# A change to a kernel

A Trainium2 kernel in Tile. Each change is traced through the code before it is run; then its result is given, and at the end why.

## The inputs

From the reference program:

~~~python
D_MODEL = 2048
BATCH = 1
SEQ = 256
DEPTH = 2
N_A_LAYERS = DEPTH // 2
N_B_LAYERS = DEPTH - N_A_LAYERS
CHUNK = 128
A_WIDTH = D_MODEL
A_GROUPS = 8
A_GROUP_DIM = A_WIDTH // A_GROUPS
HEAD_DIM = 64
N_Q_HEADS = D_MODEL // HEAD_DIM
N_KV_HEADS = 4
Q_PER_KV = N_Q_HEADS // N_KV_HEADS
WINDOW = 128
ROPE_THETA = 10000.0
D_FF = 4 * D_MODEL
LN_EPS = 1e-5
DEEPNORM_ALPHA = (2.0 * DEPTH) ** 0.25
DEEPNORM_BETA = (8.0 * DEPTH) ** -0.25
kernel_name = "yoco_sgu_swa_sink_deepnorm_trunk"
_drawn_inputs = setup_inputs
def setup_inputs(seed: int = 0) -> dict:
    key = jax.random.key(seed)
    ks = jax.random.split(key, 20)
    f32 = jnp.float32
    def nrm(k, shape, scale):
        return jax.random.normal(k, shape, f32) * scale
    x = jax.random.normal(ks[0], (BATCH, SEQ, D_MODEL), f32)
    a_w_in = nrm(ks[1], (N_A_LAYERS, D_MODEL, 2 * A_WIDTH), D_MODEL ** -0.5)
    a_b_in = nrm(ks[2], (N_A_LAYERS, 2 * A_WIDTH), 0.02)
    a_ln_v_g = 1.0 + nrm(ks[3], (N_A_LAYERS, A_WIDTH), 0.02)
    a_ln_v_b = nrm(ks[4], (N_A_LAYERS, A_WIDTH), 0.02)
    a_w_s = nrm(ks[5], (N_A_LAYERS, A_GROUPS, CHUNK, CHUNK), CHUNK ** -0.5)
    a_b_s = 1.0 + nrm(ks[6], (N_A_LAYERS, A_GROUPS, CHUNK), 0.1)
    a_w_out = nrm(ks[7], (N_A_LAYERS, A_WIDTH, D_MODEL), DEEPNORM_BETA * A_WIDTH ** -0.5)
    w_k = nrm(ks[8], (D_MODEL, N_KV_HEADS * HEAD_DIM), D_MODEL ** -0.5)
    w_v = nrm(ks[9], (D_MODEL, N_KV_HEADS * HEAD_DIM), DEEPNORM_BETA * D_MODEL ** -0.5)
    kv_w = jnp.concatenate([w_k, w_v], axis=-1)
    kv_b = nrm(ks[10], (2 * N_KV_HEADS * HEAD_DIM,), 0.02)
    b_w_q = nrm(ks[11], (N_B_LAYERS, D_MODEL, N_Q_HEADS * HEAD_DIM), D_MODEL ** -0.5)
    b_b_q = nrm(ks[12], (N_B_LAYERS, N_Q_HEADS * HEAD_DIM), 0.02)
    b_sinks = nrm(ks[13], (N_B_LAYERS, N_Q_HEADS), 1.0)
    b_w_o = nrm(ks[14], (N_B_LAYERS, N_Q_HEADS * HEAD_DIM, D_MODEL),
                DEEPNORM_BETA * (N_Q_HEADS * HEAD_DIM) ** -0.5)
    mlp_w_up = nrm(ks[15], (DEPTH, D_MODEL, D_FF), DEEPNORM_BETA * D_MODEL ** -0.5)
    mlp_w_down = nrm(ks[16], (DEPTH, D_FF, D_MODEL), DEEPNORM_BETA * D_FF ** -0.5)
    ln_g = 1.0 + nrm(ks[17], (DEPTH, 2, D_MODEL), 0.02)
    ln_b = nrm(ks[18], (DEPTH, 2, D_MODEL), 0.02)
    return {"x": x, "a_w_in": a_w_in, "a_b_in": a_b_in, "a_ln_v_g": a_ln_v_g,
            "a_ln_v_b": a_ln_v_b, "a_w_s": a_w_s, "a_b_s": a_b_s, "a_w_out": a_w_out,
            "kv_w": kv_w, "kv_b": kv_b, "b_w_q": b_w_q, "b_b_q": b_b_q,
            "b_sinks": b_sinks, "b_w_o": b_w_o, "mlp_w_up": mlp_w_up,
            "mlp_w_down": mlp_w_down, "ln_g": ln_g, "ln_b": ln_b}
def setup_inputs(seed=0):
    import zlib
    import numpy as np
    out = dict(_drawn_inputs(seed))
    spreads = {}
    factors = {'a_b_in': 8.0,
     'a_ln_v_g': 31.234,
     'a_ln_v_b': 31.882,
     'kv_b': 7.821,
     'b_b_q': 64.0,
     'b_sinks': 8.0,
     'a_b_s': 3.63,
     'b_w_q': 2.919}
    for name, (base, spread) in spreads.items():
        noise = np.random.default_rng([zlib.crc32(name.encode()), seed]).standard_normal(out[name].shape)
        drawn = base * np.exp(spread * noise) if base else spread * noise
        out[name] = __import__('jax').numpy.asarray(drawn.astype(out[name].dtype))
    for name, factor in factors.items():
        out[name] = (out[name] * factor).astype(out[name].dtype)
    return out
~~~

## The kernel

This version passes the check below. Parts that the changes do not touch are left out, as marked.

~~~python
from contextlib import ExitStack
from functools import partial
import numpy as np
import concourse.bass as bass
import concourse.tile as tile
from concourse import mybir
from concourse._compat import with_exitstack
from concourse.masks import make_identity
F32 = mybir.dt.float32
F32R = mybir.dt.float32r
AF = mybir.ActivationFunctionType
ALU = mybir.AluOpType
AX = mybir.AxisListType
P = 128
S = 256
NT = S // P
D = 2048
NK = D // P
DFF = 4 * D
CHUNKS = ((1024, 1),) * 6 + ((2048, 0),)
HD = 64
NQH = D // HD
NKV = 4
QPK = NQH // NKV
NG = 8
ALPHA = 4.0 ** 0.25
EPS = 1e-5
NEG = -3.0e38
TILE = 1024
RAW = 4
SLOTS = 5
EXTRA_SLOTS = 4
STATIONARY = (0, 5, 4, 7, 6, 2, 3)
HELD = (0, 1, 2, 4)
POOL_EVERY = 2
SCORES = (3, 5, 7)
FLIPS = (7, 9, 11)
VALUES = (9, 11, 13)
TAIL_LEAD = 6
TAIL_TURNS = (11, 12, 13, 13)
HEAD_LEAD = 8
HEAD_TURNS = (5, 7, 7, 8)
KV_TURNS = (4, 5, 6, 7)
class Weights:
    def __init__(self, tc, pool, wide, tiles, homes, operands):
        self.tc, self.nc, self.pool, self.wide = tc, tc.nc, pool, wide
        self.tiles, self.homes, self.operands = tiles, homes, operands
        self.others, self.by_pool = [], ()
        self.later = []
        self.borrowed, self.borrowed_from = [], 0
        self.raw, self.parts, self.held = {}, {}, []
        self.n_raw = self.n_split = self.n_used = 0
        self.free = {"w": SLOTS, "extra": 0}
        self.free_raw = {"w": RAW, "wide": 4}
        self.pair = None
        self.extra, self.extra_end = None, 0
        self.in_order = False
    def lend(self, pool, end):
        self.extra, self.extra_end = pool, end
        self.free["extra"] = EXTRA_SLOTS
    def borrow(self, tile, first):
        self.borrowed, self.borrowed_from = [(tile[:, i, 0], tile[:, i, 1]) for i in range(4)], first
    def _place(self, n):
        if n >= self.borrowed_from and self.borrowed:
            return "borrowed", *self.borrowed.pop(0)
        for kind, pool, bufs in (("extra", self.extra, EXTRA_SLOTS), ("w", self.pool, SLOTS)):
            left = self.extra_end - n
            if self.free[kind] and (0 < left <= EXTRA_SLOTS or left > 2 * EXTRA_SLOTS
                                    if kind == "extra" else not 0 < left <= EXTRA_SLOTS):
                self.free[kind] -= 1
                return kind, *(pool.tile([P, TILE], F32R, tag=f"w_{part}", bufs=bufs, name=f"w_{part}")
                               for part in ("hi", "lo"))
        return None
    def ahead(self, n_split=None):
        nc = self.nc
        n_split = len(self.operands) if n_split is None else n_split
        while self.n_split < min(n_split, len(self.operands)):
            place = self._place(self.n_split)
            if place is None:
                break
            kind, hi, lo = place
            at, plus, ended = self.operands[self.n_split]
            self.load(max(at, plus or 0) + 1)
            raw = self.raw[at]
            if plus is not None:
                nc.vector.tensor_tensor(out=raw, in0=raw, in1=self.raw[plus], op=ALU.add)
            for s in self.pieces(self.n_split):
                nc.scalar.copy(out=hi[:, s], in_=raw[:, s])
                engine = nc.gpsimd if self.n_split in self.by_pool else nc.vector
                sub = engine.tensor_tensor(out=lo[:, s], in0=raw[:, s], in1=hi[:, s].bitcast(F32),
                                           op=ALU.subtract)
                if self.in_order:
                    self.tc.keep_in_program_order(sub)
            for n in ended:
                self.raw.pop(n)
                self.free_raw[self.homes[n]] += 1
            self.parts[self.n_split] = (hi, lo, kind)
            self.n_split += 1
    def pieces(self, n):
        return [slice(0, TILE // 2), slice(TILE // 2, TILE)] if n == 0 else [slice(0, TILE)]
    def load(self, n):
        while self.n_raw < min(n, len(self.tiles)):
            home = self.homes[self.n_raw]
            if not self.free_raw[home]:
                break
            if home == "wide" and self.pair is None and self.free_raw[home] < 2:
                break
            self.free_raw[home] -= 1
            if home == "w":
                raw = self.pool.tile([P, TILE], F32, tag="w_raw", bufs=RAW, name="w_raw")
            elif self.pair is None:
                self.pair = self.wide.tile([P, 2, TILE], F32, tag="wide", name="w_wide")
                raw = self.pair[:, 0]
            else:
                raw, self.pair = self.pair[:, 1], None
            for s in self.pieces(self.n_raw):
                self.dma(raw[:, s], self.tiles[self.n_raw][:, s])
            self.raw[self.n_raw] = raw
            self.n_raw += 1
            if self.others:
                self.dma(*self.others.pop(0))
    def dma(self, out, in_):
        self.tc.keep_in_program_order(self.nc.sync.dma_start(out=out, in_=in_))
    def get(self, ahead=None):
        n = self.n_used
        self.n_used += 1
        self.ahead(None if ahead is None else n + 1 + ahead)
        self.load(len(self.tiles))
        for stages in self.later:
            stages.pop(0)()
        self.later[:] = [stages for stages in self.later if stages]
        hi, lo, kind = self.parts.pop(n)
        self.held.append(kind)
        return hi, lo
    def release(self):
        kind = self.held.pop(0)
        if kind != "borrowed":
            self.free[kind] += 1
@with_exitstack
def trunk(ctx: ExitStack, tc: tile.TileContext, t, out):
    nc = tc.nc
    const = ctx.enter_context(tc.tile_pool(name="const", bufs=1))
    wpool = ctx.enter_context(tc.tile_pool(name="wpool", bufs=1))
    big = ctx.enter_context(tc.tile_pool(name="big", bufs=1))
    bc = ctx.enter_context(tc.tile_pool(name="bc", bufs=2))
    work = ctx.enter_context(tc.tile_pool(name="work", bufs=2))
    small = ctx.enter_context(tc.tile_pool(name="small", bufs=2))
    psum = ctx.enter_context(tc.tile_pool(name="psum", bufs=2, space=bass.MemoryType.PSUM))
    tiles, homes, operands = [], [], []
    ends = {}
    def add_tiles(new):
        for w in new:
            tiles.append(w)
            homes.append("w")
            operands.append((len(tiles) - 1, None, (len(tiles) - 1,)))
    def add_strassen(new, home):
        r = len(tiles)
        tiles.extend(new)
        homes.extend([home] * 4)
        operands.extend([(r, None, ()), (r, r + 1, ()), (r + 1, r + 2, (r + 1,)), (r + 2, None, ()),
                         (r, r + 2, (r + 2,)), (r + 3, None, ()), (r, r + 3, (r, r + 3))])
    def tiles_of(name):
        w = t[name]
        return [w[i] for i in range(w.shape[0])]
    for name in ("win_v", "win_u", "wout", "mlp0", "kv", "wq", "wo", "mlp1"):
        if name.startswith("mlp"):
            up, down = tiles_of("up" + name[3:]), tiles_of("down" + name[3:])
            for width, rounds in CHUNKS:
                n_up, n_down = width * D // (P * TILE), width // 256
                add_tiles(up[:n_up])
                del up[:n_up]
                for n in range(rounds):
                    for g in range(width // 512):
                        add_strassen(down[:4], ("w", "wide")[g % 2])
                        del down[:4]
                for n in range(2 * rounds, 4):
                    add_tiles(down[:n_down])
                    del down[:n_down]
        else:
            some = tiles_of(name)
            if name == "wo":
                some = some[0:6] + some[8:14] + some[6:8] + some[14:]
            add_tiles(some)
        ends[name] = len(operands)
    weights = Weights(tc, wpool, bc, tiles, homes, operands)
    weights.by_pool = range(ends["kv"] + 4, ends["wq"], POOL_EVERY)
    ident = const.tile([P, P], F32, name="ident")
    make_identity(nc, ident)
    half = const.tile([P, 1], F32, name="half")
    nc.gpsimd.memset(half, -0.5)
    warm = const.tile([P, 1], F32, name="warm")
    nc.scalar.activation(out=warm, in_=half, func=AF.Gelu)
    zeros = work.tile([P, 512], F32, tag="part", name="zeros")
    nc.vector.memset(zeros, 0.0)
    for n in range(2):
        ps = psum.tile([P, 512], F32, tag="aux", name="ps_w")
        nc.tensor.matmul(out=ps, lhsT=zeros[:, 0:P], rhs=zeros, start=True, stop=True)
    def load_wide(name):
        c = bc.tile([P, D], F32, tag="wide", name=f"b_{name}")
        for s in (slice(0, D // 2), slice(D // 2, D)):
            weights.others.append((c[:, s], t[name][:, s].partition_broadcast(P)))
        return c
    def split(dst_hi, dst_lo, src):
        nc.scalar.copy(out=dst_hi, in_=src)
        nc.vector.tensor_tensor(out=dst_lo, in0=src, in1=dst_hi.bitcast(F32), op=ALU.subtract)
    def by_halves(x):
        return lambda k, part, tok: x[:, k, part * S + tok * P:part * S + (tok + 1) * P]
    def by_pairs(x):
        return lambda k, part, tok: x[:, k // 2, part, k % 2 * NT + tok, :]
    def row_steps(stat, apart=False, nk=NK):
        if apart:
            ps = [psum.tile([P, 512], F32, tag="mm", name="ps_r") for tok in range(NT)]
        else:
            both = psum.tile([P, NT, 512], F32, tag="mm", name="ps_r")
            ps = [both[:, tok, :] for tok in range(NT)]
        def step(i, tok, hi, lo):
            for j in range(2):
                k = 2 * i + j
                wh, wl = hi[:, j * 512:(j + 1) * 512], lo[:, j * 512:(j + 1) * 512]
                xh, xl = (stat(k, part, tok) for part in range(2))
                first, last = k == 0, k == nk - 1
                nc.tensor.matmul(out=ps[tok], lhsT=xh, rhs=wh, start=first, stop=False)
                nc.tensor.matmul(out=ps[tok], lhsT=xh, rhs=wl, start=False, stop=False)
                nc.tensor.matmul(out=ps[tok], lhsT=xl, rhs=wh, start=False, stop=last)
        return ps, [partial(step, i) for i in range(nk // 2)]
    def rows_product(stat, nk=NK):
        ps, steps = row_steps(stat, nk=nk)
        for i, step in enumerate(steps):
            hi, lo = weights.get()
            for tok in range(NT):
                step(tok, hi, lo)
            weights.release()
        return ps
    def col_steps(stat, merged=False):
        ps = psum.tile([P, 2, 2 * S], F32, tag="mm", name="ps_c")
        def step(i, tok, hi, lo):
            for j in range(4):
                k = 4 * i + j
                for b in range(2):
                    w = slice(j * 256 + b * P, j * 256 + (b + 1) * P)
                    first, last = k == 0, k == NK - 1
                    def high():
                        if tok is not None:
                            part, x = (a.rearrange("p (h t) -> p h t", h=2)[:, :, tok * P:(tok + 1) * P]
                                       for a in (ps[:, b, :], stat[:, k, :]))
                            nc.tensor.matmul(out=part, lhsT=hi[:, w], rhs=x,
                                             start=first and tok == 0, stop=last and tok == 1)
                        elif merged:
                            for h in range(2):
                                nc.tensor.matmul(out=ps[:, b, 0:S], lhsT=hi[:, w],
                                                 rhs=stat[:, k, h * S:(h + 1) * S],
                                                 start=first and h == 0, stop=last and h == 1)
                        else:
                            nc.tensor.matmul(out=ps[:, b, :], lhsT=hi[:, w], rhs=stat[:, k, :],
                                             start=first, stop=last)
                    def low():
                        if tok != 0:
                            nc.tensor.matmul(out=ps[:, b, 0:S], lhsT=lo[:, w], rhs=stat[:, k, 0:S],
                                             start=False, stop=False)
                    for half in ((low, high) if last else (high, low)):
                        half()
        return ps, [partial(step, i) for i in range(NK // 4)]
    def cols_product(stat, fillers=None, merged=False):
        ps, steps = col_steps(stat, merged)
        for i, step in enumerate(steps):
            hi, lo = weights.get()
            step(None, hi, lo)
            weights.release()
            if fillers is not None:
                fillers()
        return ps
    turns = []
    def skewed(steps, lead, done=None, turn_at=()):
        held = []
        for i in range(len(steps) + lead):
# ... lines 276 to 289 left out
    def gather_halves(ps, bias=None):
        part = work.tile([P, 2, S], F32, tag="part", name="part")
        if bias is None:
            nc.scalar.copy(out=part, in_=ps[:, :, S:])
        else:
            for b in range(2):
                nc.scalar.activation(out=part[:, b, :], in_=ps[:, b, S:], func=AF.Identity,
                                     bias=bias[:, b:b + 1])
        full = work.tile([P, 2, S], F32, tag="full", name="full")
        nc.vector.tensor_tensor(out=full, in0=ps[:, :, 0:S], in1=part, op=ALU.add)
        return full
    def stats_tile():
        return small.tile([P, NT, 4, 6], F32, tag="stats", name="stats")
    def moments(stats, tok):
        mv = small.tile([P, 2], F32, tag="mv", bufs=4, name="mv")
        nc.vector.bn_aggr(out=mv, in_=stats[:, tok])
        ve = small.tile([P, 1], F32, tag="ve", bufs=4, name="ve")
        nc.vector.tensor_scalar(out=ve, in0=mv[:, 1:2], scalar1=EPS, scalar2=None, op0=ALU.add)
        rstd = small.tile([P, 1], F32, tag="rstd", bufs=4, name="rstd")
        nc.gpsimd.tensor_tensor(out=rstd, in0=ve, in1=half, op=ALU.pow)
        return mv[:, 0:1], rstd
    def norm_rows(acc, stats, g, b, tok, done):
        mu, rstd = moments(stats, tok)
        shift = small.tile([P, 1], F32, tag="shift", bufs=4, name="shift")
# ... lines 314 to 329 left out
    def norm_transposed(acc, stats, g, b, xT, tok):
        def turn(q):
            pt = psum.tile([P, 4, P], F32, tag="aux", name="pt")
            for k in range(4):
                kk = slice((4 * q + k) * P, (4 * q + k + 1) * P)
                nc.tensor.transpose(out=pt[:, k, :], in_=acc[:, tok, kk], identity=ident)
            kk = slice(4 * q, 4 * q + 4)
            split(xT[:, kk, tok * P:(tok + 1) * P], xT[:, kk, S + tok * P:S + (tok + 1) * P], pt)
        norm_rows(acc, stats, g, b, tok, lambda q: turns.append(partial(turn, q)))
    def residual(acc, ps, n, stats, scale, toks=range(NT)):
        s = slice(n * 512, (n + 1) * 512)
        for tok in toks:
            nc.vector.scalar_tensor_tensor(out=acc[:, tok, s], in0=acc[:, tok, s], scalar=scale,
                                           in1=ps[tok], op0=ALU.mult, op1=ALU.add)
            if stats is not None:
                nc.vector.bn_stats(out=stats[:, tok, n, :], in_=acc[:, tok, s])
    def last_rows(x, stat, stats, scale, norm, norm_turns=True):
        ps, steps = row_steps(by_halves(stat), apart=True)
        def done(tok):
            weights.in_order = True
            residual(x, ps, 3, stats, scale, [tok])
            norm(tok)
        skewed(steps, TAIL_LEAD, done, TAIL_TURNS if norm_turns else ())
    def borrow(tag, first):
        if first < len(operands):
            weights.borrow(big.tile([P, 4, 2, TILE], F32R, tag=tag, name="lent"), first)
    def strassen_round(hT, groups, n, held, first, scale):
        own = {3: (0, 1, ALU.subtract), 5: (0, 0, ALU.add), 6: (1, 0, ALU.add)}
        def evict(o, bank):
            if o in own:
                tok, c, op = own[o]
                a = x[:, tok, (n + c) * 512:(n + c + 1) * 512]
                nc.vector.scalar_tensor_tensor(out=a, in0=a, scalar=scale, in1=bank,
                                               op0=ALU.mult, op1=op)
            elif first:
                nc.scalar.copy(out=held[:, HELD.index(o), :], in_=bank)
            else:
                a = held[:, HELD.index(o), :]
                nc.vector.tensor_tensor(out=a, in0=bank, in1=a, op=ALU.add)
        tiles = [psum.tile([P, 2, 512], F32, tag=tag, name="ps_s")
                 for tag in ("mm", "aux", "aux", "mm")]
        banks = [tiles[o // 2][:, o % 2, :] for o in range(7)]
        for g in range(groups):
            for o, a in enumerate(STATIONARY):
                hi, lo = weights.get()
                for j in range(2):
                    k = 2 * g + j
                    wh, wl = hi[:, j * 512:(j + 1) * 512], lo[:, j * 512:(j + 1) * 512]
                    xh, xl = hT[:, k, 0, a, :], hT[:, k, 1, a, :]
                    start, stop = k == 0, k == 2 * groups - 1
                    nc.tensor.matmul(out=banks[o], lhsT=xh, rhs=wh, start=start, stop=False)
                    nc.tensor.matmul(out=banks[o], lhsT=xh, rhs=wl, start=False, stop=False)
                    nc.tensor.matmul(out=banks[o], lhsT=xl, rhs=wh, start=False, stop=stop)
                weights.release()
                if g == groups - 1:
                    evict(o, banks[o])
        if scale != 1.0:
            a = x[:, 1, (n + 1) * 512:(n + 2) * 512]
            nc.scalar.mul(out=a, in_=a, mul=scale)
    def strassen_end(n, held):
        m1, m5, m7, m6 = (held[:, i, :] for i in range(4))
        (x11, x12), (x21, x22) = ([x[:, tok, (n + c) * 512:(n + c + 1) * 512] for c in range(2)]
                                  for tok in range(NT))
        for out, a, b, op in ((m6, m6, m1, ALU.subtract), (x11, x11, m1, ALU.add),
                              (x21, x21, m6, ALU.subtract), (x21, x21, m7, ALU.add),
                              (m5, m6, m5, ALU.subtract), (x12, x12, m5, ALU.add),
                              (x22, x22, m5, ALU.add), (x22, x22, m7, ALU.subtract)):
            yield partial(nc.vector.tensor_tensor, out=out, in0=a, in1=b, op=op)
    def mlp(x, xT, extra, norm, loads, tags, end):
        stats = stats_tile()
        x_tag, h_tag = tags
        helds, ends = {}, []
        for fc, (width, rounds) in enumerate(CHUNKS):
            last = fc == len(CHUNKS) - 1
            def act(c, ps):
                part = work.tile([P, 2, S], F32, tag="part", name="part")
                nc.scalar.copy(out=part, in_=ps[:, :, S:])
                full = work.tile([P, 2, S], F32, tag="full", name="full")
                def square():
                    nc.vector.tensor_tensor(out=full, in0=ps[:, :, 0:S], in1=part, op=ALU.add)
                    if rounds:
                        nc.scalar.activation(out=full, in_=full, func=AF.Relu)
                        nc.scalar.activation(out=full, in_=full, func=AF.Square)
                    else:
                        nc.vector.scalar_tensor_tensor(out=full, in0=full, scalar=0.0, in1=full,
                                                       op0=ALU.max, op1=ALU.mult)
                def keep():
                    if not rounds:
                        split(hT[:, 2 * c:2 * c + 2, 0:S], hT[:, 2 * c:2 * c + 2, S:], full)
                        return
                    a = full.rearrange("p b (t q) -> p (b t) q", t=NT)
                    b = work.tile([P, 4, P], F32, tag="part", name="sums")
                    nc.vector.tensor_tensor(out=b[:, 0:2], in0=a[:, 0:4:3],
                                            in1=a[:, 1:2].to_broadcast([P, 2, P]), op=ALU.subtract)
                    nc.vector.tensor_tensor(out=b[:, 2], in0=a[:, 0], in1=b[:, 1], op=ALU.add)
                    nc.vector.tensor_tensor(out=b[:, 3], in0=b[:, 2], in1=a[:, 2], op=ALU.subtract)
                    split(hT[:, c, 0, 0:4], hT[:, c, 1, 0:4], a)
                    split(hT[:, c, 0, 4:8], hT[:, c, 1, 4:8], b)
                weights.later.append([square, keep])
            c0 = 0
            if last:
                loads()
            if fc == 0:
                c0 = HEAD_LEAD // 4
                heads = [col_steps(xT) for _ in range(c0)]
                skewed([f for _, steps in heads for f in steps], HEAD_LEAD, turn_at=HEAD_TURNS)
            shape = [P, width // 256, 2, 8, P] if rounds else [P, NK, 2 * S]
            hT = big.tile(shape, F32R, tag=h_tag, name="hT")
            stat = by_pairs(hT) if rounds else by_halves(hT)
            scale = ALPHA if fc == 0 else 1.0
            with tc.manual_schedule(engines={mybir.EngineType.DVE, mybir.EngineType.Activation}):
                if fc == 0:
                    for c in range(c0):
                        act(c, heads[c][0])
                for c in range(c0, width // 256):
                    act(c, cols_product(xT))
                    if ends:
                        ends.pop(0)()
                    if c == 2:
                        weights.in_order = False
                if last:
                    borrow(x_tag, end)
                for n in range(0, 2 * rounds, 2):
                    first = n not in helds
                    if first:
                        helds[n] = extra.tile([P, 4, 512], F32, tag=f"held{n}", name="held")
                    strassen_round(hT, width // 512, n, helds[n], first, scale)
                for n in [n for n in helds if not any(n < 2 * r for _, r in CHUNKS[fc + 1:])]:
                    ends += strassen_end(n, helds.pop(n))
                for n in range(2 * rounds, 3 if last else 4):
                    residual(x, rows_product(stat, width // P), n, stats if last else None, scale)
            if last:
                last_rows(x, hT, stats, scale, partial(norm, stats, hT), end < len(operands))
    cos = const.tile([P, S], F32, name="cos")
    sin = const.tile([P, S], F32, name="sin")
    bk = const.tile([P, 2], F32, name="bk")
    bq = const.tile([P, NK], F32, name="bq")
    bvv = const.tile([P, NKV * HD], F32, name="bvv")
    sink = const.tile([P, NQH], F32, name="sink")
    mask = const.tile([P, 2 * P], F32, name="mask")
# ... lines 470 to 474 left out
    x = big.tile([P, NT, D], F32, tag="xa", name="x")
    xT = big.tile([P, NK, 2 * S], F32R, tag="A", name="xT")
    with tc.tile_pool(name="gating", bufs=1) as gp:
        raw = gp.tile([P, NK, S], F32, tag="uT", name="raw")
# ... lines 479 to 486 left out
        bv = gp.tile([P, NK, S], F32, tag="uT", name="bv").rearrange("p k s -> p (k s)")
# ... lines 488 to 490 left out
        bs = gp.tile([P, NG * P], F32, name="bs")
        wsT = gp.tile([P, NG, P], F32, name="wsT")
        lnv_g = bc.tile([P, D], F32, tag="wide", name="lnv_g")
        lnv_b = bc.tile([P, D], F32, tag="wide", name="lnv_b")
        bu = gp.tile([P, NK], F32, name="bu")
# ... lines 496 to 507 left out
        v = gp.tile([P, NT, D], F32, name="v")
        vstats = stats_tile()
        for n in range(4):
# ... lines 511 to 515 left out
            for tok in range(NT):
                tmp = work.tile([P, 512], F32, tag="part", name="tmp")
# ... lines 518 to 520 left out
        def norm_v():
            for tok in range(NT):
                mu, rstd = moments(vstats, tok)
                for q in range(4):
                    s = slice(q * 512, (q + 1) * 512)
                    nc.vector.scalar_tensor_tensor(out=v[:, tok, s], in0=v[:, tok, s], scalar=mu,
                                                   in1=lnv_g[:, s], op0=ALU.subtract, op1=ALU.mult)
                    nc.vector.scalar_tensor_tensor(out=v[:, tok, s], in0=v[:, tok, s], scalar=rstd,
                                                   in1=lnv_b[:, s], op0=ALU.mult, op1=ALU.add)
        uT = gp.tile([P, NK, S], F32, tag="uT", name="uT")
        yT = big.tile([P, NK, 2 * S], F32R, tag="B", name="yT")
        def gate(g):
            ps = psum.tile([P, 2, NT, P], F32, tag="aux", name="ps_g")
# ... lines 534 to 538 left out
            sg = work.tile([P, 2 * NT, P], F32, tag="part", name="sg")
# ... lines 540 to 542 left out
            y = work.tile([P, 2, S], F32, tag="full", name="y")
# ... lines 544 to 559 left out
    stats = stats_tile()
    g0, b0 = load_wide("ln_g00"), load_wide("ln_b00")
    with tc.tile_pool(name="extra0", bufs=1) as extra:
# ... lines 563 to 567 left out
        kept = []
        def norm(stats, hT, tok):
            kept[2:] = [hT]
            norm_transposed(x, stats, *kept, tok)
# ... lines 572 to 574 left out
    with tc.tile_pool(name="attn", bufs=2) as attn:
        def rope(full, scale):
            swap = attn.tile([P, 2, S], F32, tag="swap", name="swap")
# ... lines 578 to 592 left out
        psk, steps = col_steps(xT)
        psv = psum.tile([P, NT, 512], F32, tag="mm", name="ps_v")
        def v_step(i, tok, hi, lo):
            for j in range(4):
                k = 4 * i + j
                wh, wl = hi[:, j * 256:(j + 1) * 256], lo[:, j * 256:(j + 1) * 256]
                o = psv[:, tok, 0:256]
                xh = xT[:, k, tok * P:(tok + 1) * P]
                xl = xT[:, k, S + tok * P:S + (tok + 1) * P]
                first, last = k == 0, k == NK - 1
                nc.tensor.matmul(out=o, lhsT=xh, rhs=wh, start=first, stop=False)
                nc.tensor.matmul(out=o, lhsT=xh, rhs=wl, start=False, stop=False)
                nc.tensor.matmul(out=o, lhsT=xl, rhs=wh, start=False, stop=last)
        skewed(steps + [partial(v_step, i) for i in range(NK // 4)], HEAD_LEAD, turn_at=KV_TURNS)
        weights.in_order = False
        kr = rope(gather_halves(psk, bk), 1.0)
        kT = attn.tile([P, 2, NKV, S], F32R, bufs=1, name="kT")
# ... lines 610 to 617 left out
        vv = work.tile([P, NT, NKV, HD], F32, tag="full", name="vv")
        nc.vector.tensor_tensor(out=vv.rearrange("p n g d -> p n (g d)"), in0=psv[:, :, 0:256],
                                in1=bvv.unsqueeze(1).to_broadcast([P, NT, NKV * HD]), op=ALU.add)
        vp = attn.tile([P, NT, NKV, 2 * HD], F32R, bufs=1, name="vp")
        split(vp[:, :, :, 0:HD], vp[:, :, :, HD:], vv)
        oT = big.tile([P, NK, 2 * S], F32R, tag="B", name="oT")
        def attention(g, qT):
            units = [(0, 0, 8, 1), (1, 0, 4, 2), (1, 4, 4, 2)]
            st = {}
            def scores(u):
                n, h0, nh, nb = units[u]
                sc = psum.tile([P, 1024], F32, tag="aux", name="sc")
# ... lines 630 to 636 left out
                p = attn.tile([P, nh, w], F32, tag="p", bufs=3, name="p")
# ... lines 638 to 641 left out
                top = small.tile([P, nh], F32, tag="top", bufs=3, name="top")
# ... lines 643 to 645 left out
                es = small.tile([P, nh], F32, tag="es", bufs=3, name="es")
# ... lines 647 to 649 left out
                den = small.tile([P, nh], F32, tag="den", bufs=3, name="den")
# ... lines 651 to 654 left out
                rinv = small.tile([P, nh], F32, tag="rinv", bufs=3, name="rinv")
# ... lines 656 to 660 left out
            def flip(u):
                n, h0, nh, nb = units[u]
                p = st["p", u]
                ps = psum.tile([P, 8, P], F32, tag="aux", name="ps_p")
                for i in range(nh):
                    for b in range(nb):
                        nc.tensor.transpose(out=ps[:, i * nb + b, :], in_=p[:, i, b * P:(b + 1) * P],
                                            identity=ident)
                pT = bc.tile([P, 2, 8, P], F32R, tag="wide", name="pT")
                split(pT[:, 0], pT[:, 1], ps)
                st["pT", u] = pT
            def values(u):
# ... lines 673 to 675 left out
                ps = psum.tile([P, 2, 512], F32, tag="aux", name="ps_o")
# ... lines 677 to 682 left out
                part = work.tile([P, 512], F32, tag="part", name="part_o")
                o = work.tile([P, 512], F32, tag="full", name="o")
# ... lines 685 to 695 left out
        steps = []
        slot = 0
        def do_steps():
            nonlocal slot
            slot += 1
            for at, step in sorted((s for s in steps if s[0] <= slot), key=lambda s: s[0]):
                step()
            steps[:] = [s for s in steps if s[0] > slot]
        for g in range(NKV):
            qT = attn.tile([P, QPK, S], F32R, tag="qT", bufs=1, name="qT")
            for c in range(2):
                ps = cols_product(xT, do_steps, merged=True)
                q = work.tile([P, 2, S], F32, tag="full", name="q")
# ... lines 709 to 721 left out
        stats = stats_tile()
        both = [row_steps(by_halves(oT)) for _ in range(2)]
        for n, tiles in ((0, range(6)), (1, range(6)), (0, range(6, 8)), (1, range(6, 8))):
# ... lines 725 to 733 left out
    extra = ctx.enter_context(tc.tile_pool(name="extra1", bufs=1))
# ... lines 735 to 738 left out
    wide = []
    def norm_out(stats, hT, tok):
        def store(q):
            s = slice(q * 512, (q + 1) * 512)
            nc.sync.dma_start(out=out[tok * P:(tok + 1) * P, s], in_=x[:, tok, s])
        norm_rows(x, stats, *wide, tok, store)
    mlp(x, oT, extra, norm_out, lambda: wide.extend((load_wide("ln_g11"), load_wide("ln_b11"))),
        ("B", "A"), ends["mlp1"])
def row_tiles(w):
    k, n = w.shape
    return w.reshape(k // 256, 2, P, n // 512, 512).transpose(3, 0, 2, 1, 4).reshape(-1, P, TILE)
def col_tiles(w):
    k, n = w.shape
    return w.reshape(k // 512, 4, P, n // 256, 256).transpose(3, 0, 2, 1, 4).reshape(-1, P, TILE)
def strassen_tiles(w):
    b = w.reshape(-1, 2, 2, P, 2, 512).transpose(0, 2, 4, 3, 1, 5).reshape(-1, 4, P, TILE)
    return b[:, [0, 1, 3, 2]].reshape(-1, P, TILE)
def down_tiles(w):
    parts, at = [], 0
    for width, rounds in CHUNKS:
        rows = w[at:at + width]
        at += width
        parts += [strassen_tiles(rows[:, n * 1024:(n + 1) * 1024]) for n in range(rounds)]
        if rounds < 2:
            parts.append(row_tiles(rows[:, rounds * 1024:]))
    return np.concatenate(parts)
def by_partition(v):
    return v.reshape(-1, P).T
def tables():
    f32 = np.float32
    freq = f32(10000.0) ** (-np.arange(0, HD, 2, dtype=f32) / f32(HD))
    ang = np.arange(S, dtype=f32)[:, None] * freq[None, :]
    cos, sin = np.cos(ang).T, np.sin(ang).T
    return np.concatenate([cos] * 4).astype(f32), np.concatenate([-sin, sin] * 2).astype(f32)
def layout(i):
    a = {k: np.asarray(v) for k, v in i.items()}
# ... lines 775 to 797 left out
def kernel(**inputs):
    import concourse.bacc as bacc
    from concourse.bass_utils import run_bass_kernel_spmd
    arrays = layout(inputs)
    nc = bacc.Bacc("TRN2", target_bir_lowering=False, num_devices=1)
    t = {k: nc.dram_tensor(f"in_{k}", v.shape, mybir.dt.from_np(v.dtype), kind="ExternalInput").ap()
         for k, v in arrays.items()}
    out = nc.dram_tensor("out", (S, D), F32, kind="ExternalOutput").ap()
    with tile.TileContext(nc) as tc:
        trunk(tc, t, out)
    r = run_bass_kernel_spmd(nc, [{f"in_{k}": v for k, v in arrays.items()}], core_ids=[0])
    return r.results[0]["out"].reshape(1, S, D)
~~~

## The check

Each version is built for the chip and then run in the instruction-level simulator with its race detector on. The run must end, and the outputs must be finite and agree with the reference within bounds. A version can fail by a data race, a semaphore race, a deadlock, NaN or inf, wrong values, a read of memory that it has not written, or a refusal by the build. The simulator fills memory that was never written with NaN and refuses most reads of bytes that still belong to an earlier tile. Tile gives a tile its slot at its first write; tiles of one tag take their slots in the order in which the code first writes them, while other ready work may be reordered; a deadlock over slots is found when the kernel is built.

## Change 1, to the kernel above

~~~diff
--- before.py
+++ after.py
@@ -30,8 +30,8 @@
 RAW = 4
 SLOTS = 5
 EXTRA_SLOTS = 4
-STATIONARY = (0, 5, 4, 7, 6, 2, 3)
-HELD = (0, 1, 2, 4)
+STATIONARY = (0, 7, 5, 4, 6, 2, 3)
+HELD = (0, 2, 3, 4)
 POOL_EVERY = 2
 SCORES = (3, 5, 7)
 FLIPS = (7, 9, 11)
@@ -41,6 +41,20 @@
 HEAD_LEAD = 8
 HEAD_TURNS = (5, 7, 7, 8)
 KV_TURNS = (4, 5, 6, 7)
+def down_steps(groups, rounds):
+    plain = [("plain", (n, i)) for n in range(2 * rounds, 4) for i in range(2 * groups)]
+    if not rounds:
+        return plain
+    steps = []
+    for part in (range(4), range(4, 7)):
+        steps += [("strassen", (g, o)) for g in range(groups) for o in part]
+    every = -(-len(steps) // len(plain))
+    out = []
+    for i, step in enumerate(steps):
+        out.append(step)
+        if (i + 1) % every == 0 and plain:
+            out.append(plain.pop(0))
+    return out + plain
 class Weights:
     def __init__(self, tc, pool, wide, tiles, homes, operands):
         self.tc, self.nc, self.pool, self.wide = tc, tc.nc, pool, wide
@@ -51,8 +65,8 @@
         self.raw, self.parts, self.held = {}, {}, []
         self.n_raw = self.n_split = self.n_used = 0
         self.free = {"w": SLOTS, "extra": 0}
-        self.free_raw = {"w": RAW, "wide": 4}
-        self.pair = None
+        self.free_raw = RAW
+        self.pairs = []
         self.extra, self.extra_end = None, 0
         self.in_order = False
     def lend(self, pool, end):
@@ -79,40 +93,50 @@
             if place is None:
                 break
             kind, hi, lo = place
-            at, plus, ended = self.operands[self.n_split]
-            self.load(max(at, plus or 0) + 1)
+            at, add, ended = self.operands[self.n_split]
+            self.load(max((at,) + (add or ())) + 1)
             raw = self.raw[at]
-            if plus is not None:
-                nc.vector.tensor_tensor(out=raw, in0=raw, in1=self.raw[plus], op=ALU.add)
             for s in self.pieces(self.n_split):
                 nc.scalar.copy(out=hi[:, s], in_=raw[:, s])
+                if add is not None:
+                    into, plus = (self.raw[n] for n in add)
+                    nc.vector.tensor_tensor(out=into, in0=into, in1=plus, op=ALU.add)
                 engine = nc.gpsimd if self.n_split in self.by_pool else nc.vector
                 sub = engine.tensor_tensor(out=lo[:, s], in0=raw[:, s], in1=hi[:, s].bitcast(F32),
                                            op=ALU.subtract)
                 if self.in_order:
                     self.tc.keep_in_program_order(sub)
             for n in ended:
-                self.raw.pop(n)
-                self.free_raw[self.homes[n]] += 1
+                self.end(n)
             self.parts[self.n_split] = (hi, lo, kind)
             self.n_split += 1
+    def end(self, n):
+        self.raw.pop(n)
+        if self.homes[n] == "w":
+            self.free_raw += 1
+            return
+        for pair in self.pairs:
+            if n in pair[1]:
+                pair[2].append(n)
+        self.pairs = [pair for pair in self.pairs if len(pair[2]) < 2]
     def pieces(self, n):
         return [slice(0, TILE // 2), slice(TILE // 2, TILE)] if n == 0 else [slice(0, TILE)]
     def load(self, n):
         while self.n_raw < min(n, len(self.tiles)):
-            home = self.homes[self.n_raw]
-            if not self.free_raw[home]:
-                break
-            if home == "wide" and self.pair is None and self.free_raw[home] < 2:
-                break
-            self.free_raw[home] -= 1
-            if home == "w":
+            if self.homes[self.n_raw] == "w":
+                if not self.free_raw:
+                    break
+                self.free_raw -= 1
                 raw = self.pool.tile([P, TILE], F32, tag="w_raw", bufs=RAW, name="w_raw")
-            elif self.pair is None:
-                self.pair = self.wide.tile([P, 2, TILE], F32, tag="wide", name="w_wide")
-                raw = self.pair[:, 0]
             else:
-                raw, self.pair = self.pair[:, 1], None
+                if not self.pairs or len(self.pairs[-1][1]) == 2:
+                    if len(self.pairs) == 2:
+                        break
+                    self.pairs.append((self.wide.tile([P, 2, TILE], F32, tag="wide", name="w_wide"),
+                                       [], []))
+                pair, began, _ = self.pairs[-1]
+                raw = pair[:, len(began)]
+                began.append(self.n_raw)
             for s in self.pieces(self.n_raw):
                 self.dma(raw[:, s], self.tiles[self.n_raw][:, s])
             self.raw[self.n_raw] = raw
@@ -153,12 +177,26 @@
             tiles.append(w)
             homes.append("w")
             operands.append((len(tiles) - 1, None, (len(tiles) - 1,)))
-    def add_strassen(new, home):
-        r = len(tiles)
-        tiles.extend(new)
-        homes.extend([home] * 4)
-        operands.extend([(r, None, ()), (r, r + 1, ()), (r + 1, r + 2, (r + 1,)), (r + 2, None, ()),
-                         (r, r + 2, (r + 2,)), (r + 3, None, ()), (r, r + 3, (r, r + 3))])
+    def add_down(width, rounds, down):
+        groups = width // 512
+        at = {}
+        for kind, i in down_steps(groups, rounds):
+            if kind == "plain":
+                add_tiles([down.pop(0)])
+                continue
+            g, o = i
+            for name in {0: ("B11",), 1: ("B22", "B12"), 5: ("B21",)}.get(o, ()):
+                at[g, name] = len(tiles)
+                tiles.append(down.pop(0))
+                homes.append("wide" if name in ("B11", "B12") else "w")
+            b11, b12, b22, b21 = (at.get((g, name)) for name in ("B11", "B12", "B22", "B21"))
+            operands.append([(b11, None, ()),
+                             (b22, (b11, b12), ()),
+                             (b11, (b12, b22), ()),
+                             (b12, (b11, b22), (b12, b22)),
+                             (b11, None, ()),
+                             (b21, (b11, b21), (b21,)),
+                             (b11, None, (b11,))][o])
     def tiles_of(name):
         w = t[name]
         return [w[i] for i in range(w.shape[0])]
@@ -166,16 +204,10 @@
         if name.startswith("mlp"):
             up, down = tiles_of("up" + name[3:]), tiles_of("down" + name[3:])
             for width, rounds in CHUNKS:
-                n_up, n_down = width * D // (P * TILE), width // 256
+                n_up = width * D // (P * TILE)
                 add_tiles(up[:n_up])
                 del up[:n_up]
-                for n in range(rounds):
-                    for g in range(width // 512):
-                        add_strassen(down[:4], ("w", "wide")[g % 2])
-                        del down[:4]
-                for n in range(2 * rounds, 4):
-                    add_tiles(down[:n_down])
-                    del down[:n_down]
+                add_down(width, rounds, down)
         else:
             some = tiles_of(name)
             if name == "wo":
@@ -200,9 +232,13 @@
         for s in (slice(0, D // 2), slice(D // 2, D)):
             weights.others.append((c[:, s], t[name][:, s].partition_broadcast(P)))
         return c
+    def high(dst_hi, src):
+        nc.scalar.copy(out=dst_hi, in_=src)
+    def low(dst_lo, src, dst_hi):
+        nc.vector.tensor_tensor(out=dst_lo, in0=src, in1=dst_hi.bitcast(F32), op=ALU.subtract)
     def split(dst_hi, dst_lo, src):
-        nc.scalar.copy(out=dst_hi, in_=src)
-        nc.vector.tensor_tensor(out=dst_lo, in0=src, in1=dst_hi.bitcast(F32), op=ALU.subtract)
+        high(dst_hi, src)
+        low(dst_lo, src, dst_hi)
     def by_halves(x):
         return lambda k, part, tok: x[:, k, part * S + tok * P:part * S + (tok + 1) * P]
     def by_pairs(x):
@@ -353,8 +389,9 @@
     def borrow(tag, first):
         if first < len(operands):
             weights.borrow(big.tile([P, 4, 2, TILE], F32R, tag=tag, name="lent"), first)
-    def strassen_round(hT, groups, n, held, first, scale):
-        own = {3: (0, 1, ALU.subtract), 5: (0, 0, ALU.add), 6: (1, 0, ALU.add)}
+    def strassen_steps(hT, groups, n, held, first, scale):
+        own = {1: (0, 1, ALU.subtract), 5: (0, 0, ALU.add), 6: (1, 0, ALU.add)}
+        banks = {}
         def evict(o, bank):
             if o in own:
                 tok, c, op = own[o]
@@ -366,26 +403,26 @@
             else:
                 a = held[:, HELD.index(o), :]
                 nc.vector.tensor_tensor(out=a, in0=bank, in1=a, op=ALU.add)
-        tiles = [psum.tile([P, 2, 512], F32, tag=tag, name="ps_s")
-                 for tag in ("mm", "aux", "aux", "mm")]
-        banks = [tiles[o // 2][:, o % 2, :] for o in range(7)]
-        for g in range(groups):
-            for o, a in enumerate(STATIONARY):
-                hi, lo = weights.get()
-                for j in range(2):
-                    k = 2 * g + j
-                    wh, wl = hi[:, j * 512:(j + 1) * 512], lo[:, j * 512:(j + 1) * 512]
-                    xh, xl = hT[:, k, 0, a, :], hT[:, k, 1, a, :]
-                    start, stop = k == 0, k == 2 * groups - 1
-                    nc.tensor.matmul(out=banks[o], lhsT=xh, rhs=wh, start=start, stop=False)
-                    nc.tensor.matmul(out=banks[o], lhsT=xh, rhs=wl, start=False, stop=False)
-                    nc.tensor.matmul(out=banks[o], lhsT=xl, rhs=wh, start=False, stop=stop)
-                weights.release()
-                if g == groups - 1:
-                    evict(o, banks[o])
-        if scale != 1.0:
-            a = x[:, 1, (n + 1) * 512:(n + 2) * 512]
-            nc.scalar.mul(out=a, in_=a, mul=scale)
+            if o == 6 and scale != 1.0:
+                a = x[:, 1, (n + 1) * 512:(n + 2) * 512]
+                nc.scalar.mul(out=a, in_=a, mul=scale)
+        def step(g, o):
+            if o not in banks:
+                two = psum.tile([P, 2, 512], F32, tag="aux", name="ps_s")
+                banks[o], banks[o + 1] = two[:, 0, :], two[:, 1, :]
+            hi, lo = weights.get()
+            for j in range(2):
+                k = 2 * g + j
+                wh, wl = hi[:, j * 512:(j + 1) * 512], lo[:, j * 512:(j + 1) * 512]
+                xh, xl = (hT[:, k, part, STATIONARY[o], :] for part in range(2))
+                start, stop = k == 0, k == 2 * groups - 1
+                nc.tensor.matmul(out=banks[o], lhsT=xh, rhs=wh, start=start, stop=False)
+                nc.tensor.matmul(out=banks[o], lhsT=xh, rhs=wl, start=False, stop=False)
+                nc.tensor.matmul(out=banks[o], lhsT=xl, rhs=wh, start=False, stop=stop)
+            weights.release()
+            if g == groups - 1:
+                evict(o, banks[o])
+        return step
     def strassen_end(n, held):
         m1, m5, m7, m6 = (held[:, i, :] for i in range(4))
         (x11, x12), (x21, x22) = ([x[:, tok, (n + c) * 512:(n + c + 1) * 512] for c in range(2)]
@@ -398,34 +435,41 @@
     def mlp(x, xT, extra, norm, loads, tags, end):
         stats = stats_tile()
         x_tag, h_tag = tags
-        helds, ends = {}, []
+        held, ends = None, []
         for fc, (width, rounds) in enumerate(CHUNKS):
             last = fc == len(CHUNKS) - 1
             def act(c, ps):
                 part = work.tile([P, 2, S], F32, tag="part", name="part")
                 nc.scalar.copy(out=part, in_=ps[:, :, S:])
                 full = work.tile([P, 2, S], F32, tag="full", name="full")
-                def square():
+                def gather():
                     nc.vector.tensor_tensor(out=full, in0=ps[:, :, 0:S], in1=part, op=ALU.add)
-                    if rounds:
-                        nc.scalar.activation(out=full, in_=full, func=AF.Relu)
-                        nc.scalar.activation(out=full, in_=full, func=AF.Square)
-                    else:
+                    if not rounds:
                         nc.vector.scalar_tensor_tensor(out=full, in0=full, scalar=0.0, in1=full,
                                                        op0=ALU.max, op1=ALU.mult)
-                def keep():
-                    if not rounds:
-                        split(hT[:, 2 * c:2 * c + 2, 0:S], hT[:, 2 * c:2 * c + 2, S:], full)
-                        return
-                    a = full.rearrange("p b (t q) -> p (b t) q", t=NT)
+                if not rounds:
+                    hi, lo = (hT[:, 2 * c:2 * c + 2, i * S:(i + 1) * S] for i in range(2))
+                    weights.later.append([gather, partial(high, hi, full), partial(low, lo, full, hi)])
+                    return
+                a = full.rearrange("p b (t q) -> p (b t) q", t=NT)
+                his, los = ([hT[:, c, i, h:h + 4] for h in (0, 4)] for i in range(2))
+                sums = []
+                def square():
+                    nc.scalar.activation(out=full, in_=full, func=AF.Relu)
+                    nc.scalar.activation(out=full, in_=full, func=AF.Square)
+                def add():
                     b = work.tile([P, 4, P], F32, tag="part", name="sums")
                     nc.vector.tensor_tensor(out=b[:, 0:2], in0=a[:, 0:4:3],
                                             in1=a[:, 1:2].to_broadcast([P, 2, P]), op=ALU.subtract)
                     nc.vector.tensor_tensor(out=b[:, 2], in0=a[:, 0], in1=b[:, 1], op=ALU.add)
                     nc.vector.tensor_tensor(out=b[:, 3], in0=b[:, 2], in1=a[:, 2], op=ALU.subtract)
-                    split(hT[:, c, 0, 0:4], hT[:, c, 1, 0:4], a)
-                    split(hT[:, c, 0, 4:8], hT[:, c, 1, 4:8], b)
-                weights.later.append([square, keep])
+                    high(his[0], a)
+                    sums.append(b)
+                def both():
+                    high(his[1], sums[0])
+                    low(los[0], a, his[0])
+                weights.later.append([gather, square, add, both,
+                                      lambda: low(los[1], sums[0], his[1])])
             c0 = 0
             if last:
                 loads()
@@ -449,15 +493,29 @@
                         weights.in_order = False
                 if last:
                     borrow(x_tag, end)
-                for n in range(0, 2 * rounds, 2):
-                    first = n not in helds
+                strassen, rows = None, {}
+                if rounds:
+                    first = held is None
                     if first:
-                        helds[n] = extra.tile([P, 4, 512], F32, tag=f"held{n}", name="held")
-                    strassen_round(hT, width // 512, n, helds[n], first, scale)
-                for n in [n for n in helds if not any(n < 2 * r for _, r in CHUNKS[fc + 1:])]:
-                    ends += strassen_end(n, helds.pop(n))
-                for n in range(2 * rounds, 3 if last else 4):
-                    residual(x, rows_product(stat, width // P), n, stats if last else None, scale)
+                        held = extra.tile([P, 4, 512], F32, name="held")
+                    strassen = strassen_steps(hT, width // 512, 0, held, first, scale)
+                for kind, i in down_steps(width // 512, rounds):
+                    if kind == "strassen":
+                        strassen(*i)
+                        continue
+                    n, i = i
+                    if n == 3 and last:
+                        break
+                    if n not in rows:
+                        rows[n] = row_steps(stat, nk=width // P)
+                    hi, lo = weights.get()
+                    for tok in range(NT):
+                        rows[n][1][i](tok, hi, lo)
+                    weights.release()
+                    if i == width // 256 - 1:
+                        residual(x, rows[n][0], n, stats if last else None, scale)
+                if rounds and not any(r for _, r in CHUNKS[fc + 1:]):
+                    ends += strassen_end(0, held)
             if last:
                 last_rows(x, hT, stats, scale, partial(norm, stats, hT), end < len(operands))
     cos = const.tile([P, S], F32, name="cos")
@@ -750,18 +808,20 @@
 def col_tiles(w):
     k, n = w.shape
     return w.reshape(k // 512, 4, P, n // 256, 256).transpose(3, 0, 2, 1, 4).reshape(-1, P, TILE)
-def strassen_tiles(w):
-    b = w.reshape(-1, 2, 2, P, 2, 512).transpose(0, 2, 4, 3, 1, 5).reshape(-1, 4, P, TILE)
-    return b[:, [0, 1, 3, 2]].reshape(-1, P, TILE)
 def down_tiles(w):
-    parts, at = [], 0
+    out, at = [], 0
     for width, rounds in CHUNKS:
-        rows = w[at:at + width]
+        c = w[at:at + width].reshape(-1, P, 4, 512)
         at += width
-        parts += [strassen_tiles(rows[:, n * 1024:(n + 1) * 1024]) for n in range(rounds)]
-        if rounds < 2:
-            parts.append(row_tiles(rows[:, rounds * 1024:]))
-    return np.concatenate(parts)
+        for kind, i in down_steps(width // 512, rounds):
+            if kind == "plain":
+                n, k = i
+                out.append(c[2 * k:2 * k + 2, :, n])
+                continue
+            g, o = i
+            for r, n in {0: ((0, 0),), 1: ((1, 1), (0, 1)), 5: ((1, 0),)}.get(o, ()):
+                out.append(c[4 * g + r:4 * g + 4:2, :, n])
+    return np.stack(out).transpose(0, 2, 1, 3).reshape(-1, P, TILE)
 def by_partition(v):
     return v.reshape(-1, P).T
 def tables():
~~~

### Trace

1. Hunks in order.
- Constants: `STATIONARY`, `HELD` changed.
- `down_steps`: new order of Strassen and plain steps.
- `Weights.__init__`: `free_raw` an integer, `pairs` list (tags `w_raw`, `wide`).
- `ahead`/`end`/`load`: the add prepares a later operand; pair bookkeeping.
- `add_down`: tiles, homes, operands.
- `high`/`low` separated.
- `strassen_steps`: `own`, all banks on tag `aux`, scaling moved into `evict`.
- `act`: 2 deferred stages become 3 or 5 (tags `part`, `full`, tile `hT`).
- `mlp`: the loop follows `down_steps`; row products on `mm`.
- `down_tiles`: host layout.

2. `down_steps(2, 1)`: 8 plain steps (n=2,3; i=0..3), 14 Strassen steps, `every` = 2. Order: s00 s01 p20 s02 s03 p21 s10 s11 p22 s12 s13 p23 s04 s05 p30 s06 s14 p31 s15 s16 p32 p33. With `rounds` 0 and groups 4: n=0..3, i=0..7; n=3 goes to `last_rows`, as before.

3. Does the algebra match the old pairing? Old operands: B11, B11+B12, B12+B22, B22, B11+B12+B22, B21, the total, with `STATIONARY` 0,5,4,7,6,2,3. New: o0 B11; o1 B22, then b11+=b12; o2 B11+B12, then b12+=b22; o3 B12+B22, then b11+=b22; o4 B11+B12+B22; o5 B21, then b11+=b21; o6 the total. These pair with 0,7,5,4,6,2,3, the same products. `own[1]` is the old `own[3]`; `HELD` (0,2,3,4) gives m1,m5,m7,m6 in the old order. Each add writes a tile other than `at`, after any earlier split of that tile in program order. The algebra holds.

4. Layout: `c[4g+r:4g+4:2, :, n]` takes row blocks 4g+r and 4g+r+2, as the old reshape did; o1 emits (1,1) then (0,1), matching `("B22", "B12")`. Plain tiles take blocks 2k, 2k+1, column n. The tile orders agree.

5. Raw tiles. Load order per chunk: B11g0(wide), B22g0(w), B12g0(wide), p20, p21, B11g1, B22g1, B12g1, p22, p23, B21g0, p30, B21g1, p31..p33. Each group fills one pair, so two pairs occupy the `bufs=2` of `wide`; both end by s16. At most one B22 is held among the 4 `w_raw` slots, and each other `w` tile ends at its own split. No operand waits on an unloadable tile. `load_wide` tiles under `loads()` appear only in the last chunk, after the pairs have ended.

6. PSUM: `aux` tiles hold [P,2,512] fp32, two banks each. s00 creates tile A (banks o0,o1), s02 tile B (o2,o3), s04 tile C, s06 tile D. C needs A's slot, freed by the evicts at s10 and s11; D needs B's, freed at s12 and s13. Both precede in program order. Each product has its own bank with one `start`, so the rule in the Trainium skill, PSUM — Partial Sum Buffer, on two open groups in one bank is not touched. `rows[2]` at p20 takes the `mm` slot of c=2, read by `gather` earlier; `rows[3]` takes that of c=3. No cycle here.

7. When do the deferred stages run? `get` pops one stage per list per call: `for stages in self.later: stages.pop(0)()`. `act(3, ...)` is appended after the last up-projection `get`, so its stages run at the gets of s00 (gather), s01 (square), p20 (add, `high(his[0])`), s02 (both), s03 (last `low`). `act(2)` runs four stages during the four gets of c=3 and its last `low`, writing `hT[:, 2, 1, 4:8]`, at s00's get.

8. Who reads `hT` before these writes? Strassen group 0 reads `hT[:, k]` for k=0,1, complete. Group 1 (k=2,3) starts at s10, the seventh get, after s03. Plain step i reads k=2i, 2i+1 through `by_pairs`: `x[:, k // 2, part, ...]`, so c=i, entries 0..3. p20 reads c=0, p21 c=1, p22 c=2, p23 c=3 at the twelfth get. All are written first in a steady chunk.

9. The last chunk: `act(7)` runs gather, high, low at plain gets 0,1,2; step i reads k=2i,2i+1 (c=i), so c=7 is read at get 7. In order.

10. Tag `part` and `full` with `bufs=2`, steady state. `part_c` is written at `act(c)`; gather frees it at the next get; `sums_c` is written at get 3 and last read at get 5. `part_{c+1}` is written after get 4, while only `sums_c` is live: two slots suffice. `sums_{c+1}` at get 7 finds both earlier tiles released. `full_c` lives from get 1 to get 4; `full_{c+1}` starts at get 5. Steady state fits.

11. The head, fc=0: c0 = 2, so `act(0)` and `act(1)` are called back to back. `part0` and `part1` are written at once and fill both slots. Both lists then advance together over the gets of c=2:
- get 1: gather0, gather1 write `full0`, `full1` and free both `part` slots.
- get 2: squares.
- get 3: `sums0`, `sums1` take both `part` slots.
- get 4: both0, both1; each `sums` is read by `high(his[1], sums[0])`.
- then `act(2)`: `nc.scalar.copy(out=part, in_=ps[:, :, S:])` writes `part2`, a third live tile.
- get 5 (first of c=3): `low(los[1], sums[0], his[1])` for c=0 and c=1, the last readers of the `sums`, then gather2.

12. Does `part2` deadlock? It needs the slot of `sums0`, released after the VectorE `low` of get 5. That `low` reads `sums0` and `his[1]`, both written at get 4 or earlier, so its data do not depend on `part2`. The block runs under `tc.manual_schedule(engines={DVE, Activation})`; the Trainium skill does not say what that fixes, but its name points to program order on both engines. In `get`, `self.ahead(...)` comes before the stages. At get 5 a slot was just freed by `weights.release()` after get 4, so `ahead` emits `nc.scalar.copy(out=hi...)` and the `subtract` into `lo` that reads `hi`. `by_pool` covers only the `wq` range, so this subtract is on VectorE.

13. The chain in program order: ScalarE has the `part2` copy, then the weight `hi` copy. VectorE has the weight `lo` subtract, then `low` on `sums0`. The `part2` copy waits for `low`; `low` stands behind the subtract; the subtract waits for the `hi` copy; that copy stands behind `part2`. The Trainium skill, TensorE: Matmul & The Clock Gate, lists the ScalarE and VectorE queues as strict FIFO. The cycle closes. Previously `keep` finished both `sums` at get 2, before `act(2)`, so the old code had no third live tile. The lending to `extra` slots is left out; a split at get 5 is the usual case, and the pattern occurs in both MLPs.

14. Remaining: scaling of `x[:, 1, 512:1024]` at s16's evict precedes `strassen_end`; `residual` for n=2,3 fires at i=3 = `width // 256 - 1`. Names resolve, and space barely changes.

15. Weighing: algebra, layout, `hT` ordering and PSUM close. The one fault is the `part` slot cycle at fc=0, resting on program order under `manual_schedule` and on a weight split at get 5. A slot deadlock is found at build, ahead of any run-time fault. The forecast is a deadlock.

Verdict before the run: it deadlocks (chance of passing: 17 in 100).

### Result

The version deadlocked.

~~~text
DeadlockException: Deadlock detected!
Tile part_2771 (needed by I-2772, InstTensorCopy from kernel.py::443) is waiting for a slot of tag 'part' (without tag= or offset=, a tile's tag is its name) of pool 'work' (bufs=2); all of that tag's slots are held by sums_2720, sums_2725.
Tile w_raw_2805 (needed by I-2806, InstDMACopy from kernel.py::147) is waiting for a slot of tag 'w_raw' (without tag= or offset=, a tile's tag is its name) of pool 'wpool' (bufs=4); all of that tag's slots are held by w_raw_2664, w_raw_2668, w_raw_2718, w_raw_2780.
Tile ps_r_2905 (needed by I-2918, InstMatmult from kernel.py::258) is waiting for a slot of tag 'mm' of pool 'psum' (bufs=2); all of that tag's slots are held by ps_c_2658, ps_c_2774.
If the tiles on a line above must be live at the same time, raise bufs= for their tag or give some of them another tag.
  line 866, in kernel: with tile.TileContext(nc) as tc:
~~~

## Trying a fix

Steps 11 to 13 found this fault: `part_2771` is `part2`, and `sums_2720` and `sums_2725` hold both slots until the lows of get 5. The `w_raw_2805` and `ps_r_2905` lines follow from it. Both lows must precede `act(2)`, so the fifth stage joins `both`.

~~~diff
--- before.py
+++ after.py
@@ -469,6 +469,6 @@
                     high(his[1], sums[0])
                     low(los[0], a, his[0])
-                weights.later.append([gather, square, add, both,
-                                      lambda: low(los[1], sums[0], his[1])])
+                    low(los[1], sums[0], his[1])
+                weights.later.append([gather, square, add, both])
             c0 = 0
             if last:
~~~

Each list now has four stages, as many as the gets of one column product, so the last readers of both `sums` are issued at get 4, before the `part2` copy. Those lows need only copies already issued. No tile or byte is added, and `hT` is complete earlier than before. The remaining risk is a second fault hidden behind the deadlock, in the raw pairs or in the new order of the steps; the recount finds none. Chance of passing: 88 in 100.

The patched version passed the check.

The pass confirms that issuing both lows in `both` cures the fault; that the two other waits followed from it is borne out, since nothing else changed. The patched version was not run on a chip. It gives up only the fifth stage's own get. A separate tag for `sums` with two slots would also take them out of the way of `part2`, but at 4 KiB more per partition the pools would no longer fit in the about 208 KiB. One correction: "Each list now has four stages" holds for the chunks with Strassen rounds; the last chunk's lists have three. A second: "Both lows must precede `act(2)`" is too strict. The copy needs one slot, so one of the two lows before it would be enough; the patch moves both.

## Why change 1 failed

A tag with `bufs=2` takes a third tile only after the last access to one of the two is done, here by a reader; the message's own "all of that tag's slots are held" shows `part2` waiting for that. Where the engines keep program order, that reader must not stand behind work that needs the third tile. In the original kernel `keep` issued every reader of both `sums` at get 2 of c=2, well before `act(2)`.

On a chip. The build stops while the instructions are being ordered, so no program exists and nothing reaches a chip.

The trace in hindsight. Steps 11 to 13 decided it, and the message confirms the holders that step 11 named. Step 12 inferred what `manual_schedule` fixes; the deadlock, and the pass once the last `low` was issued before the copy, support a fixed order. Step 13 assumed a weight split at get 5, which rests on slot counts and the left-out lending lines. Line 443 is the `nc.scalar.copy` in `act`, so the blocked copy is on ScalarE as step 13 placed it; the rest of its chain is not printed and remains likely, not confirmed. Step 5 has two false details. By the order in step 2, p31 comes before B21g1. B22g0, p20, p21 and B22g1 are four `w` tiles in a row, so they can fill the four `w_raw` slots together, and two B22 tiles can be held at once. Its conclusion stands, since the tiles are still split and ended in the order in which they are loaded or sooner than a later load needs their slots. The pass of the patched version agrees with that conclusion and with the other steps from 3 to 9.

To carry over. When deferred stages are lengthened, count each tag's live tiles at the head of the loop, where several stage lists advance together. Where all the slots are held and the engines keep program order, check that the last reader of at least one of them does not stand, directly or through another engine, behind the next tile's first write.
